# A change to a kernel

A Trainium2 kernel in raw Bass. Each change is traced through the code before it is run; then its result is given, and at the end why.

## The inputs

From the reference program:

~~~python
D_MODEL = 1024
BATCH = 1
SEQ = 256
DEPTH = 1
EPS = 1e-6
ROPE_THETA = 500000.0
Q_BLOCK = 128
MLA_HEADS = 8
MLA_Q_LORA = 256
MLA_KV_LORA = 128
MLA_NOPE = 64
MLA_ROPE = 32
MLA_V = 64
DSA_HEADS = 8
DSA_HEAD_DIM = 64
DSA_ROT = DSA_HEAD_DIM // 4
IDX_HEADS = 8
IDX_DIM = 64
IDX_ROT = IDX_DIM // 4
TOPK_MAX = 256
N_EXPERTS = 32
TOP_K = 4
D_FF = 1024
SWIGLU_LIMIT = 7.0
SWIGLU_ALPHA = 1.702
EXPERT_BLOCK = 256
IN_SPLITS = (MLA_Q_LORA, MLA_KV_LORA, MLA_ROPE,
             DSA_HEADS * DSA_HEAD_DIM, DSA_HEAD_DIM, DSA_HEAD_DIM,
             IDX_HEADS * IDX_DIM, IDX_DIM, IDX_HEADS,
             D_MODEL, D_MODEL)
D_IN = 256 + 128 + 32 + 512 + 64 + 64 + 512 + 64 + 8 + D_MODEL + D_MODEL
kernel_name = 'hybrid_mla_dsa_gated_moe_block'
_drawn_inputs = setup_inputs
def setup_inputs(seed: int = 0) -> dict:
    key = jax.random.key(seed)
    ks = jax.random.split(key, 20)
    f32 = jnp.float32
    L = DEPTH
    def nrm(k, shape, scale):
        return jax.random.normal(k, shape, f32) * scale
    def gain(k, shape):
        return 1.0 + 0.1 * jax.random.normal(k, shape, f32)
    return {
        'x': nrm(ks[0], (BATCH, SEQ, D_MODEL), 1.0),
        'positions': jnp.tile(jnp.arange(SEQ, dtype=jnp.int32)[None, :], (BATCH, 1)),
        'attn_norm_g': gain(ks[1], (L, D_MODEL)),
        'w_in': nrm(ks[2], (L, D_MODEL, D_IN), D_MODEL ** -0.5),
        'mla_q_norm_g': gain(ks[3], (L, MLA_Q_LORA)),
        'mla_w_uq': nrm(ks[4], (L, MLA_Q_LORA, MLA_HEADS * (MLA_NOPE + MLA_ROPE)), MLA_Q_LORA ** -0.5),
        'mla_kv_norm_g': gain(ks[5], (L, MLA_KV_LORA)),
        'mla_w_ukv': nrm(ks[6], (L, MLA_KV_LORA, MLA_HEADS * (MLA_NOPE + MLA_V)), MLA_KV_LORA ** -0.5),
        'w_branch_mla': nrm(ks[7], (L, MLA_HEADS * MLA_V, D_MODEL), (MLA_HEADS * MLA_V) ** -0.5),
        'w_branch_dsa': nrm(ks[8], (L, DSA_HEADS * DSA_HEAD_DIM, D_MODEL), (DSA_HEADS * DSA_HEAD_DIM) ** -0.5),
        'w_out': nrm(ks[9], (L, D_MODEL, D_MODEL), D_MODEL ** -0.5),
        'ffn_norm_g': gain(ks[10], (L, D_MODEL)),
        'router_w': nrm(ks[11], (L, D_MODEL, N_EXPERTS), D_MODEL ** -0.5),
        'router_b': nrm(ks[12], (L, N_EXPERTS), 0.01),
        'w_gate_up': nrm(ks[13], (L, N_EXPERTS, D_MODEL, 2 * D_FF), D_MODEL ** -0.5),
        'b_gate_up': nrm(ks[14], (L, N_EXPERTS, 2 * D_FF), 0.02),
        'w_down': nrm(ks[15], (L, N_EXPERTS, D_FF, D_MODEL), D_FF ** -0.5),
        'b_down': nrm(ks[16], (L, N_EXPERTS, D_MODEL), 0.02),
        'final_norm_g': gain(ks[17], (D_MODEL,)),
    }
def setup_inputs(seed=0):
    import zlib
    import numpy as np
    out = dict(_drawn_inputs(seed))
    spreads = {}
    factors = {'b_gate_up': 5.161, 'b_down': 5.973}
    for name, (base, spread) in spreads.items():
        noise = np.random.default_rng([zlib.crc32(name.encode()), seed]).standard_normal(out[name].shape)
        drawn = base * np.exp(spread * noise) if base else spread * noise
        out[name] = __import__('jax').numpy.asarray(drawn.astype(out[name].dtype))
    for name, factor in factors.items():
        out[name] = (out[name] * factor).astype(out[name].dtype)
    return out
~~~

## The kernel

This version passes the check below. Parts that the changes do not touch are left out, as marked.

~~~python
from contextlib import ExitStack
import numpy as np
import concourse.bass as bass
from concourse import mybir
ALU = mybir.AluOpType
ACT = mybir.ActivationFunctionType
AXX = mybir.AxisListType.X
F32 = mybir.dt.float32
F32R = mybir.dt.float32r
I32 = mybir.dt.int32
P = 128
TOKENS, D = 256, 1024
TT = TOKENS // P
EPS = 1e-6
# ... lines 15 to 20 stand in the diff
HD, ROT = 64, 16
TOPK = min(256, TOKENS // 4)
GATES_AT = Q_LORA + KV_LORA + ROPE + 2 * HEADS * HD + 3 * HD + HEADS
D_IN = GATES_AT + 2 * D
# ... lines 25 to 28 left out
EXPERTS, EXP_K, FF = 32, 4, 1024
LIMIT, ALPHA = 7.0, 1.702
SLOTS = 64
CHUNKS = TOKENS // SLOTS
TABLE = EXPERTS * (CHUNKS + 1)
KC = D // P
BLK = 512
UNIT = KC * BLK
HALF = BLK // 2
RING = 6
FRONT_UNITS = 13
GU_UNITS, DN_UNITS = 4, 2
UNITS = GU_UNITS + DN_UNITS
SLOTS_W = 2 * UNITS
PARTS = {7: 2, 8: 2, 9: 4, 10: 2, 11: 4}
ORDER = (6, 7, 1, 8, 2, 3, 4, 9, 10, 5, 0, 11)
Z_UNITS = [[(C_QI, 512)], [(C_KB, 128), (C_KI, HD + HEADS)], [(C_QB, 512)], [(0, C_QB)]]
BATCHES = [(0, (0, 1, 2, 3)), (0, (4, 5, 6, 7)),
# ... lines 47 to 53 stand in the diff
CONST = {"ident": P, "ones": P, "slot": P, "before": P, "causal": P, "invfreq": ROPE // 2}
CONST_AT = {}
for _name, _n in CONST.items():
    CONST_AT[_name] = sum(CONST[k] for k in CONST_AT)
KEPT = CONST_AT["before"]
def constants():
    r = np.arange(P)
    part = {
        "ident": np.eye(P),
        "before": (r[:, None] < r[None, :]),
        "ones": np.ones((P, P)),
        "slot": np.broadcast_to(r[None, :] % SLOTS, (P, P)),
# ... lines 66 to 70 left out
def build(nc, x, positions, attn_norm_g, w_in, mla_q_norm_g, mla_w_uq, mla_kv_norm_g, mla_w_ukv,
# ... lines 72 to 75 left out
    with ctx:
        def sb(name, shape, dt=F32, scope=ctx):
            return scope.enter_context(nc.sbuf_tensor(name, shape, dt))
        def sem(name):
            return ctx.enter_context(nc.semaphore(name))
        cst = sb("cst", [P, KEPT])
        xs = sb("x_res", [P, TT, D])
        bias_gu = sb("bias_gu", [P, EXPERTS, 16])
        stat = sb("stat", [P, 16])
        posc = sb("posc", [P, TT, TABLE])
        gates = sb("gates", [P, TT, TABLE])
        n_items = sb("n_items", [P, 2], I32)
        g_tok = sb("g_tok", [P, 2, 4])
        def fb(name, shape, dt=F32):
            return sb(name, shape, dt, front)
# ... lines 91 to 111 left out
        pick = fb("pick", [P, 3, TOKENS])
        allow = fb("allow", [P, TT, TOKENS])
# ... lines 114 to 117 left out
        mlaT = fb("mlaT", [P, 4, TOKENS])
        dsaT = fb("dsaT", [P, 4, TOKENS])
        sgT = fb("sgT", [P, KC, 2, TOKENS])
        hT = fb("hT", [P, KC, TOKENS])
        x1T = fb("x1T", [P, KC, TOKENS])
        x1T_flat = x1T[:, :, :].rearrange("p c t -> p (c t)")
        bgu = x1T_flat[0:EXPERTS, :]
        qmT = x1T_flat[0:QK, :].rearrange("p (h t) -> p h t", h=HEADS)
        bd = fb("bd", [P, D])
        sq = fb("sq", [P, D])
        rstd_row = sq[:, BLK:BLK + TOKENS]
# ... lines 129 to 135 stand in the diff
        g_q = fb("g_q", [P, 2])
        g_kv = fb("g_kv", [P, 1])
        pos_i = fb("pos_i", [P, TT], I32)
        pos_f = fb("pos_f", [P, TT])
# ... lines 140 to 144 left out
        top8 = fb("top8", [P, TT, 8])
# ... lines 146 to 148 left out
        rw = fb("rw", [P, KC, EXPERTS])
        rb = fb("rb", [P, EXPERTS])
# ... lines 151 to 161 left out
        final_g = raw[:, ORDER[0], 0:D]
        B = [ctx.enter_context(nc.psum_tensor(f"bank{i}", [P, BLK], F32)) for i in range(8)]
        ZB, TB, SB, VB = B[0:2], B[2:4], B[4:6], B[6:8]
        TURN = TB + SB
        IDX_BANKS = (SB, TB, SB)
        ACC, GU, PREP, DN = B[0:4], B[4:6], B[6], B[7]
        def const(name, rows=P):
            a = CONST_AT[name]
            if a < KEPT:
                return cst[0:rows, a:a + CONST[name]]
            return cst2[0:rows, a - KEPT:a - KEPT + CONST[name]]
        ident = const("ident")
        x_in = [sem(f"x_in{t}") for t in range(TT)]
        cst_in = sem("cst_in")
        cst2_in = sem("cst2_in")
# ... lines 177 to 183 stand in the diff
        raw_in = [sem(f"raw_in{i}") for i in range(SLOTS_W)]
        out_done = sem("out_done")
        act_step = sem("act_step")
        dve_step = sem("dve_step")
# ... lines 188 to 243 left out
        wo_ps = sem("wo_ps")
        x1_ok = sem("x1_ok")
        f_sq = sem("f_sq")
        f_ms = sem("f_ms")
        f_rt = sem("f_rt")
        x1T_ps = sem("x1T_ps")
        x1T_ok = sem("x1T_ok")
        x1T_last = sem("x1T_last")
        rw_ok = sem("rw_ok")
        lg_ps = sem("lg_ps")
        lg_mx = sem("lg_mx")
        lg_ex = sem("lg_ex")
        sel_ok = sem("sel_ok")
# ... lines 257 to 262 stand in the diff
        hot_ok = sem("hot_ok")
        gated_ok = sem("gated_ok")
        gath_ps = sem("gath_ps")
        gath_ev = sem("gath_ev")
# ... lines 267 to 306 left out
        U_UP, U_G, U_BR, U_WO = 4, 5, 9, 11
# ... lines 308 to 346 left out
            def step(ins):
                n[0] += 1
                ins.then_inc(signal, 1)
                eng.wait_ge(signal, n[0])
# ... lines 351 to 353 left out
        def _(sp):
            sp.dma_start(cst[:, :], consts[:, 0:KEPT]).then_inc(cst_in, 16)
            sp.dma_start(xs[:, 0, :], x[0, 0:P, :]).then_inc(x_in[0], 16)
            def load_front(n):
# ... lines 358 to 360 left out
                if n == 0:
                    c0, w = Z_UNITS[0][0]
                    for k, landed in enumerate((z_half, done)):
                        cs = slice(4 * k, 4 * k + 4)
                        sp.dma_start(unit3(0, w)[:, cs, :], w_in_v[:, cs, c0:c0 + w]).then_inc(landed, 16)
                elif n == 1:
                    at = 0
                    for c0, w in Z_UNITS[1]:
                        sp.dma_start(unit3(1, 200)[:, :, at:at + w], w_in_v[:, :, c0:c0 + w]).then_inc(done, 16)
                        at += w
                elif n < 4:
                    c0, w = Z_UNITS[n][0]
                    sp.dma_start(unit3(n, w), w_in_v[:, :, c0:c0 + w]).then_inc(done, 16)
# ... lines 374 to 376 left out
                elif n < U_BR:
                    c0 = GATES_AT + (n - U_G) * BLK
                    sp.dma_start(unit3(n), w_in_v[:, :, c0:c0 + BLK]).then_inc(done, 16)
                elif n < U_WO:
                    sp.dma_start(br_w[n - U_BR], w_br_v[n - U_BR]).then_inc(done, 16)
                else:
                    c0 = (n - U_WO) * BLK
                    sp.dma_start(unit3(n), w_out_v[:, :, c0:c0 + BLK]).then_inc(done, 16)
# ... lines 385 to 388 left out
            load_front(0)
            sp.dma_start(xs[:, 1, :], x[0, P:2 * P, :]).then_inc(x_in[1], 16)
            load_front(1)
# ... lines 392 to 399 stand in the diff
            sp.dma_start(g_tok[:, :, :], ffn_norm_g[0].rearrange("(h p c) -> p h c", h=2, c=4)).then_inc(bd_in, 16)
            for q in range(4):
                sp.dma_start(bd[q * EXPERTS:(q + 1) * EXPERTS, :], b_down[0]).then_inc(bd_in, 16)
# ... lines 403 to 409 left out
            used_up(sp, 7)
            load_gate_up(0, 2, ORDER[2])
            sp.wait_ge(s_mx, 12)
# ... lines 413 to 418 stand in the diff
            load_gate_up(1, 2, ORDER[6])
            load_gate_up(1, 3, ORDER[7])
            sp.wait_ge(br_ok, 2 * KC)
# ... lines 422 to 426 left out
            sp.wait_ge(lg_ps, 2)
            load_gate_up(2, 1, ORDER[11])
            def load_round(j, last):
                even = sp.snap((2 * j) % EXPERTS)
                odd = sp.snap((2 * j + 1) % EXPERTS)
                even_last = sp.snap((2 * j + (EXPERTS - 1)) % EXPERTS)
                even_next = sp.snap((2 * j + 2) % EXPERTS)
# ... lines 434 to 436 left out
                def load_parts(k, src):
                    sp.wait_ge(used, SLOTS_W * j + (k + 1 - SLOTS_W))
                    n = PARTS.get(k, 1)
                    for c in range(n):
                        at = slice(c * UNIT // n, (c + 1) * UNIT // n)
                        done = part_in[k][c] if c < n - 1 else raw_in[ORDER[k]]
                        sp.dma_start(raw[:, ORDER[k], at], src(at)).then_inc(done, 16)
# ... lines 444 to 471 left out
            sp.dma_start(out[0, 0:P, 0:BLK], xs[:, 0, 0:BLK]).then_inc(out_done, 16)
# ... lines 473 to 476 left out
        def _(pe):
            def gemm(o, lhs, rhs, n, start=True):
                for c in range(n):
                    mm = pe.matmul(o, lhs(c), rhs(c), start=start and c == 0, stop=c == n - 1)
                return mm
            def turned(o, src):
                return pe.transpose(o, src, ident)
# ... lines 484 to 489 left out
            def turn_x(t):
                pe.wait_ge(x_in[t], 16)
                for c in range(KC):
                    tr = turned(B[2 + 2 * t + c // 4][:, (c % 4) * P:(c % 4 + 1) * P], xs[:, t, c:D:KC])
# ... lines 494 to 642 left out
            def turn_probs(b):
# ... lines 644 to 646 left out
                for m in range(4):
                    at = (m % 2) * 2 + m // 2 if b >= 8 else m
                    tr = turned(TB[b % 2][:, at * P:(at + 1) * P], prob[:, b % 2, m * P:(m + 1) * P])
                tr.then_inc(pT_ps, 1)
            def values(b):
                t, heads = BATCHES[b]
                pe.wait_ge(pT_ok, b + 1)
                for kt in range(t + 1):
                    for n, h in enumerate(heads):
                        m = n * (t + 1) + kt
                        half = V_DIM * (h % 2)
                        mm = pe.matmul(VB[t][half:half + V_DIM, (h // 2) * P:(h // 2 + 1) * P], v_ml[:, kt, h, :],
                                       probT[:, b % 2, m * P:(m + 1) * P], start=kt == 0, stop=kt == t)
                mm.then_inc(pv_ps, 1)
            def pair_values(b):
# ... lines 662 to 665 left out
                at = (heads[0] // 2) * P
                for kt in range(t + 1):
                    for k in range(2):
                        mm = pe.matmul(VB[t][V_DIM * k:V_DIM * (k + 1), at:at + n], z_kv[:, kt, HD:2 * HD],
                                       probT[:, (b + k) % 2, kt * n:(kt + 1) * n], start=kt == 0, stop=kt == t)
                        if kt == t:
                            mm.then_inc(pv_ps, 1)
# ... lines 673 to 687 left out
            def branch(i, mc):
                o = (mlaT, dsaT)[i]
                return gemm(SB[mc % 2][:, i * TOKENS:(i + 1) * TOKENS],
# ... lines 691 to 699 left out
            for mc in range(KC):
                if mc >= 2:
                    pe.wait_ge(br_ok, 2 * (mc - 1) - 1)
                    branch(0, mc)
                branch(1, mc).then_inc(br_ps, 1)
            landed_front(pe, U_WO)
# ... lines 706 to 756 stand in the diff
                        mm = pe.matmul(PREP[half * SLOTS:(half + 1) * SLOTS, :], onehot[:, t, :],
                                       xs[:, t, half * BLK:(half + 1) * BLK], start=t == 0, stop=t == TT - 1)
                mm.then_inc(gath_ps, 1)
            def turn_tokens(i):
                pe.wait_ge(gath_ev, i + 1)
                for c in range(4):
                    tr = turned(PREP[:, c * P:(c + 1) * P], ev[:, c:BLK:4])
                tr.then_inc(xT_ps, 1)
# ... lines 765 to 770 stand in the diff
            pairs = pe.value_load(n_items[0:1, 1:2], min_val=EXPERTS // 2 - 2, max_val=EXPERTS * CHUNKS // 2 - 2) + 2
            def turn_scatter(i):
                pe.wait_ge(gated_ok, i + 1)
                for t in range(TT):
                    tr = turned(PREP[:, t * P:(t + 1) * P], gated[:, t, :])
                tr.then_inc(sc_ps, 1)
            def scatter(i):
                pe.wait_ge(sc_ok, i + 1)
                pe.wait_ge(dn_ev, i + 1)
                for t in range(TT):
                    for half in range(2):
                        rows = slice(half * SLOTS, (half + 1) * SLOTS)
                        mm = pe.matmul(ACC[2 * t + half][:, :], scat[rows, t * P:(t + 1) * P], ev[rows, :],
                                       start=False, stop=True, skip_group_check=True)
                    mm.then_inc(scat_ps, 1)
            def start_sums():
                pe.wait_ge(gT_ok, 1)
                pe.wait_ge(bd_in, 16 * 5)
                for t in range(TT):
                    for n in range(2):
                        rows = slice((2 * t + n) * EXPERTS, (2 * t + n + 1) * EXPERTS)
                        mm = pe.matmul(ACC[2 * t + n][:, :], gateT[rows, t * P:(t + 1) * P], bd[rows, n * BLK:(n + 1) * BLK],
                                       start=True, stop=True)
                mm.then_inc(sums_ok, 1)
            def gate_up(j, odd, u, parted=False):
# ... lines 796 to 803 left out
                last = u == GU_UNITS - 1
                for k in range(2):
                    b, c = u // 2, 2 * (u % 2) + k
                    for pair in range(2):
                        if parted:
                            landed_part(pe, j, place, 2 * k + pair)
                        for half in range(2):
                            at = k * 2 * FF + pair * FF + half * BLK
                            mm = pe.matmul(GU[pair][half * SLOTS:(half + 1) * SLOTS, :], xT[:, c, b, :],
                                           w[:, at:at + BLK], start=u == 0 and k == 0, stop=last and k == 1)
                        if last and k == 1 and pair == 0:
                            mm.then_inc(glu_ps, 1)
                mm.then_inc(used, 1)
            def down(j, odd, u, parted=False, chunks=range(4)):
# ... lines 818 to 823 left out
                for c in chunks:
                    if parted:
                        landed_part(pe, j, place, c)
                    for half in range(2):
                        at = c * D + half * BLK
                        mm = pe.matmul(DN[half * SLOTS:(half + 1) * SLOTS, :], actT[:, c, u, :], w[:, at:at + BLK],
# ... lines 830 to 832 left out
            def last_down(j, u, chunks):
# ... lines 834 to 837 left out
                for c in chunks:
                    landed_part(pe, j, place, c)
                    for q, bank in enumerate(GU):
                        for half in range(2):
                            at = c * D + half * BLK + q * HALF
                            mm = pe.matmul(bank[half * SLOTS:(half + 1) * SLOTS, 0:HALF], xT[:, c, u, :], w[:, at:at + HALF],
# ... lines 844 to 921 left out
        def _(act):
# ... lines 923 to 979 left out
            act.copy(stat[:, 6:7], stat[:, 10:11]).then_inc(c_sq, 1)
            act.wait_ge(c_ms, 1)
            act.activation(stat[:, 7:11], stat[:, 7:11], ACT.Sqrt).then_inc(c_rt, 1)
# ... lines 983 to 986 left out
            for t in range(TT):
                act.wait_ge(up_ps, 2 * t + 1)
                q_flat = q_ml[:, t, :, :].rearrange("p h d -> p (h d)")
                act.activation(q_flat[:, 0:BLK], SB[0][:, :], ACT.Copy, scale=stat[:, 11 + t:12 + t]).then_inc(up_a, 1)
                act.activation(q_flat[:, BLK:768], SB[1][:, 0:256], ACT.Copy, scale=stat[:, 11 + t:12 + t]).then_inc(up_a, 1)
                act.wait_ge(up_ps, 2 * t + 2)
                for j in range(2):
                    src = VB[j][:, :].rearrange("p (h d) -> p h d", h=4)
                    act.activation(k_ml[:, t, 4 * j:4 * j + 4, 0:NOPE], src[:, :, 0:NOPE], ACT.Copy,
                                   scale=stat[:, 13 + t:14 + t]).then_inc(up_a, 1)
            gate_evac()
            for j in range(4):
                act.wait_ge(mT_ps, 2 * j + 1)
                act.copy(qmT[:, 2 * j:2 * j + 2, :].rearrange("p h t -> p (h t)"), TURN[2 * j % 4][0:QK, :]).then_inc(mq_ok, 1)
# ... lines 1001 to 1009 left out
            def out_of(b):
                if b % 6 in (1, 5):
# ... lines 1012 to 1014 left out
                    act.copy(to[:, :, t * P:(t + 1) * P], VB[t][:, :].rearrange("p (j q) -> p j q", j=4)).then_inc(pv_ok, 1)
            exps(0)
            for b in range(12):
# ... lines 1018 to 1024 left out
                    gate_evac()
                act.wait_ge(pT_ps, b + 1)
                act.copy(probT[:, b % 2, :], TB[b % 2][:, :]).then_inc(pT_ok, 1)
            out_of(11)
# ... lines 1029 to 1058 stand in the diff
                act.wait_ge(sc_ps, i + 1)
                act.copy(scat, PREP[:, 0:TOKENS]).then_inc(sc_ok, 1)
            def glu_out(i):
                act.wait_ge(glu_ps, i + 1)
                if not isinstance(i, int) or i > 0:
                    act.wait_ge(act_ok, i)
                act.copy(ev_gu[:, 0, :], GU[0][:, :]).then_inc(glu_ev, 1)
            def sigmoid(i):
                act.wait_ge(glu_ok, i + 1)
                act.activation(sig, glu, ACT.Sigmoid, scale=ALPHA).then_inc(sig2_ok, 1)
            def down_out(down_done):
                act.wait_ge(used, down_done)
                act.copy(ev[:, :], DN[:, :]).then_inc(dn_ev, 1)
# ... lines 1072 to 1092 left out
            act.copy(ev[:, 0:HALF], GU[0][:, 0:HALF]).then_inc(dn_ev, 1)
            act.wait_ge(used, UNITS * items)
            act.copy(ev[:, HALF:BLK], GU[1][:, 0:HALF]).then_inc(dn_ev, 1)
            def squared(t, n):
                act.activation(raw[:, ORDER[10 + n], t * BLK:(t + 1) * BLK], ACC[2 * t + n][:, :], ACT.Square,
                               scale=D ** -0.5, accum_out=stat[:, 7 + 2 * t + n:8 + 2 * t + n]).then_inc(y_sq, 1)
            def y_root(t):
                act.wait_ge(y_half, t + 1)
                act.wait_ge(y_sq, 2 * t + 2)
                act.activation(stat[:, 4 + t:5 + t], stat[:, 8 + 2 * t:9 + 2 * t], ACT.Sqrt,
                               bias=stat[:, 2 + t:3 + t]).then_inc(y_rt, 1)
            def scaled(t, n):
                at = slice(n * BLK, (n + 1) * BLK)
                act.wait_ge(fin_r, t + 1)
                act.wait_ge(yg_ok, 2 * t + 2)
                act.activation(xs[:, t, at], xs[:, t, at], ACT.Copy, scale=stat[:, t:t + 1]).then_inc(o_act, 1)
# ... lines 1109 to 1119 left out
            for n in range(2):
                at = slice(n * BLK, (n + 1) * BLK)
# ... lines 1122 to 1124 left out
        def _(dve):
# ... lines 1126 to 1139 left out
            dve.memset(stat[:, 14:15], 1.0).then_inc(one_ok, 1)
            dve.wait_ge(g_in_in, 16)
            def hidden(t):
                for k in range(2):
                    dve.wait_ge(hT_ps, 2 * t + k + 1)
                    dve.tensor_tensor(hT[:, 4 * k:4 * k + 4, t * P:(t + 1) * P], B[2 + 2 * t + k][:, :].rearrange("p (c n) -> p c n", c=4),
                                      g_in[:, 4 * k:4 * k + 4].unsqueeze(2).to_broadcast([P, 4, P]), ALU.mult).then_inc(hT_ok, 1)
            def x_rstd(t):
                dve.wait_ge(x_sq, t + 1)
                dve.tensor_scalar(stat[:, 2 + t:3 + t], stat[:, t:t + 1], 1.0 / D, EPS, ALU.mult, ALU.add).then_inc(x_ms, 1)
                dve.wait_ge(x_rt, t + 1)
                dve.reciprocal(stat[:, t:t + 1], stat[:, 4 + t:5 + t]).then_inc(x_rs, 1)
                dve.wait_ge(x_rs, t + 1)
                dve.tensor_scalar(diag[:, t, :], ident, stat[:, t:t + 1], None, ALU.mult).then_inc(diag_ok, 1)
# ... lines 1154 to 1159 left out
            for t in range(TT):
                dve.tensor_scalar(ang[:, 1, t, :], const("invfreq"), pos_f[:, t:t + 1], None, ALU.mult)
                last = dve.tensor_scalar(ang[:, 0, t, :], const("invfreq"), pos_f[:, t:t + 1], None, ALU.mult)
# ... lines 1163 to 1169 left out
            for _ in range(3):
                part = float((np.float32(rest).view(np.uint32) & np.uint32(0xFFFFF000)).view(np.float32))
                rest -= part
                step(dve.scalar_tensor_tensor(out=ang[:], in0=turns[:], scalar=-part, in1=ang[:], op0=ALU.mult, op1=ALU.add))
            step(dve.tensor_scalar(ang[:, 0], ang[:, 0], float(np.pi / 2), None, ALU.add))
# ... lines 1175 to 1178 left out
            dve.tensor_copy(rstd_row, B[6][:, 0:TOKENS]).then_inc(row_ok, 1)
# ... lines 1180 to 1183 left out
            step(rotate(z_kv[:, :, 2 * HD:3 * HD].unsqueeze(2)[:, :, :, 0:ROT], 1, ROT // 2, 2))
            step(dve.tensor_scalar(w_idx[:, :, :], z_kv[:, :, 3 * HD:3 * HD + HEADS], HEADS ** -0.5, None, ALU.mult))
            step(dve.tensor_copy(kk[:, :, :, :], z_kv[:, :, 2 * HD:3 * HD].unsqueeze(2).to_broadcast([P, TT, 2, HD])))
            rotate(z_qi[:, :, :].rearrange("p t (h d) -> p t h d", h=HEADS)[:, :, :, 0:ROT], HEADS, ROT // 2, 2).then_inc(qi_rot, 1)
# ... lines 1188 to 1195 stand in the diff
                dve.wait_ge(idx_rl, b + 1)
                for m, h in enumerate(heads):
                    src = prob[:, b % 2, m * w:(m + 1) * w]
                    if h == 0:
                        ins = dve.tensor_scalar(score[:, t, 0:w], src, w_idx[:, t, h:h + 1], None, ALU.mult)
                    else:
                        ins = dve.scalar_tensor_tensor(out=score[:, t, 0:w], in0=src, scalar=w_idx[:, t, h:h + 1],
                                                       in1=score[:, t, 0:w], op0=ALU.mult, op1=ALU.add)
# ... lines 1204 to 1207 left out
            for t in range(TT):
                last = dve.tensor_tensor(score[:, t, t * P:(t + 1) * P], score[:, t, t * P:(t + 1) * P], const("causal"), ALU.add)
            step(last)
            def topk():
                for t in range(TT):
# ... lines 1213 to 1221 left out
                    thr = top8[:, t, 7:8]
# ... lines 1223 to 1233 left out
            dve.tensor_scalar(stat[:, 9:11], stat[:, 9:11], 1.0 / KV_LORA, EPS, ALU.mult, ALU.add).then_inc(c_ms, 1)
            for c in range(2):
                dve.wait_ge(c_ps, 1)
                last = dve.tensor_scalar(c_qT[:, c, :], TB[0][:, c * TOKENS:(c + 1) * TOKENS], g_q[:, c:c + 1], None, ALU.mult)
            last.then_inc(c_ok, 1)
            dve.wait_ge(c_ps, 2)
            dve.tensor_scalar(c_kvT[:, :], TB[1][:, 0:TOKENS], g_kv[:, 0:1], None, ALU.mult).then_inc(c_ok, 1)
            dve.wait_ge(c_rt, 1)
            dve.reciprocal(stat[:, 11:15], stat[:, 7:11]).then_inc(c_rs, 1)
# ... lines 1243 to 1246 left out
            for t in range(TT):
                dve.wait_ge(up_ps, 2 * t + 2)
                dve.wait_ge(up_a, 4 * t + 4)
                for j in range(2):
                    src = VB[j][:, :].rearrange("p (h d) -> p h d", h=4)
                    dve.tensor_scalar(v_ml[:, t, 4 * j:4 * j + 4, :], src[:, :, NOPE:NOPE + V_DIM],
                                      stat[:, 13 + t:14 + t], None, ALU.mult).then_inc(up_d, 1)
# ... lines 1254 to 1257 left out
            def masked(b):
                t, heads = (BATCHES + PAIR_BATCHES)[b]
                w, n = P * (t + 1), len(heads)
                scale = (QK if b < 6 else HD) ** -0.5
# ... lines 1262 to 1277 left out
            def normalised(b):
# ... lines 1279 to 1282 left out
                step(dve.reciprocal(den[:, b % 2, 0:n], den[:, b % 2, 0:n]))
                dve.tensor_tensor(pr, pr, den[:, b % 2, 0:n].unsqueeze(2).to_broadcast([P, n, w]), ALU.mult).then_inc(p_ok, 1)
# ... lines 1285 to 1293 left out
            for mc in range(KC):
                dve.wait_ge(br_ps, mc + 1)
                dve.wait_ge(sig_ok, mc // 2 + 1)
                sg = sgT[:, mc, :, :].rearrange("p a t -> p (a t)")
# ... lines 1298 to 1354 stand in the diff
                                            stat[:, t:t + 1], ALU.is_equal, ALU.mult)
                hot.then_inc(hot_ok, 1)
            def weigh_tokens(i):
                for t in range(TT):
                    gd = dve.tensor_scalar(gated[:, t, :], const("slot"), posc[:, t, bass.ds(i, 1)],
# ... lines 1360 to 1366 stand in the diff
            step(dve.tensor_reduce(r_s[:, 0, 0:1], r_s[:, 0, 1:4], AXX, ALU.add))
            dve.tensor_scalar(n_items[:, 0:1], r_s[:, 0, 0:1], float(EXPERTS - 2), None, ALU.add)
            dve.tensor_scalar(n_items[:, 1:2], r_s[:, 0, 0:1], 0.5, float(EXPERTS // 2 - 2), ALU.mult, ALU.add).then_inc(n_ok, 1)
            dve.wait_ge(n_ok, 1)
            items = dve.value_load(n_items[0:1, 0:1], min_val=EXPERTS - 2, max_val=EXPERTS * CHUNKS - 2) + 2
# ... lines 1372 to 1374 left out
            def tokens_in(i):
                dve.wait_ge(xT_ps, i + 1)
                dve.tensor_tensor(xT[:, :, :, :], PREP[:, :].rearrange("p (c h s) -> p c h s", c=4, h=2),
                                  g_tok[:, :, :].rearrange("p h c -> p c h").unsqueeze(3).to_broadcast([P, 4, 2, SLOTS]),
                                  ALU.mult).then_inc(xT_ok, 1)
            def activate(i, last=False):
                e = i % EXPERTS if isinstance(i, int) else dve.snap(i % EXPERTS)
                def add_bias(pair):
                    dve.wait_ge(turn_ps, 2 * i + (pair + 1))
                    dve.tensor_tensor(gub[:, pair, :].rearrange("p (j s) -> p j s", s=SLOTS),
                                      GU[pair][:, :].rearrange("p (j s) -> p j s", s=SLOTS),
                                      bias_gu[:, bass.ds(e, 1), 8 * pair:8 * pair + 8].rearrange("p a j -> p (a j)")
                                      .unsqueeze(2).to_broadcast([P, 8, SLOTS]), ALU.add).then_inc(bias_ok, 1)
# ... lines 1388 to 1401 left out
                dve.scalar_tensor_tensor(out=lin, in0=lin, scalar=1.0, in1=glu, op0=ALU.add, op1=ALU.mult).then_inc(prod_ok, 1)
# ... lines 1403 to 1419 left out
            for t in range(TT):
                for n in range(2):
                    at = slice(n * BLK, (n + 1) * BLK)
# ... lines 1423 to 1522 left out
~~~

## The check

Each version is built for the chip and then run in the instruction-level simulator with its race detector on. The run must end, and the outputs must be finite and agree with the reference within bounds. A version can fail by a data race, a semaphore race, a deadlock, NaN or inf, wrong values, a read of memory that it has not written, or a refusal by the build. The simulator fills memory that was never written with NaN and refuses most reads of bytes that still belong to an earlier tile.

## Change 1, to the kernel above

~~~diff
--- before.py
+++ after.py
@@ -15,6 +15,7 @@
 THETA = 500000.0
 NEG = -1.0e30
 REMOVED = -3.0e38
+ABSENT = 3.0e38
 HEADS = 8
 Q_LORA, KV_LORA, NOPE, ROPE, V_DIM = 256, 128, 64, 32, 64
 QK = NOPE + ROPE
@@ -47,7 +48,7 @@
            (1, (0, 1)), (1, (2, 3)), (1, (4, 5)), (1, (6, 7))]
 PAIR_BATCHES = [(0, (0, 2, 4, 6)), (0, (1, 3, 5, 7)),
                 (1, (0, 2)), (1, (1, 3)), (1, (4, 6)), (1, (5, 7))]
-WARM = (4, 10, 6, 4)
+WARM = (2, 4, 3, 4)
 GATES_IDX = (2,)
 GATES_ATT = (0, 1, 2, 3, 4, 5, 6, 7, 8, 9, 10)
 GATES_FIRST = (6, 8, 10)
@@ -129,7 +130,9 @@
         z_kv = sq[:, 0:TT * 200].rearrange("p (t n) -> p t n", t=TT)
         gateT = fb("gateT", [P, BLK])
         cst2 = fb("cst2", [P, SLOTS + SLOTS + 2 * P])
-        lg, r_a, r_b, sel, gate, pm = (fb(f"route{k}", [P, TT, EXPERTS]) for k in range(6))
+        lg, r_a, r_b, gate, pm = (fb(f"route{k}", [P, TT, EXPERTS]) for k in range(5))
+        selx = fb("selx", [P, 1 + TT, EXPERTS])
+        sel = selx[:, 1:1 + TT, :]
         r_s = fb("r_s", [P, TT, 4])
         g_in = fb("g_in", [P, KC])
         g_ffn = fb("g_ffn", [P, KC])
@@ -177,7 +180,8 @@
         early_in = sem("early_in")
         g_in_in = sem("g_in_in")
         small_in = sem("small_in")
-        SMALL = 16 * 6
+        SMALL = 16 * 4
+        router_in = sem("router_in")
         bd_in = sem("bd_in")
         final_in = sem("final_in")
         part_in = {k: [sem(f"part_in{k}_{c}") for c in range(n - 1)] for k, n in PARTS.items()}
@@ -257,6 +261,8 @@
         gate_ok = sem("gate_ok")
         gates_ok = sem("gates_ok")
         pos_ps = sem("pos_ps")
+        tot_ps = sem("tot_ps")
+        zero_ok = sem("zero_ok")
         gT_ps = sem("gT_ps")
         gT_ok = sem("gT_ok")
         n_ok = sem("n_ok")
@@ -392,8 +398,6 @@
             sp.dma_start(bgu, b_gate_up[0]).then_inc(small_in, 16)
             sp.dma_start(g_q[:, :], mla_q_norm_g[0].rearrange("(p c) -> p c", c=2)).then_inc(small_in, 16)
             sp.dma_start(g_kv[:, :], mla_kv_norm_g[0].rearrange("(p c) -> p c", c=1)).then_inc(small_in, 16)
-            sp.dma_start(rw[:, :, :], router_w[0].rearrange("(p c) n -> p c n", c=KC)).then_inc(small_in, 16)
-            sp.dma_start(g_ffn[:, :], ffn_norm_g[0].rearrange("(p c) -> p c", c=KC)).then_inc(small_in, 16)
             sp.dma_start(rb[:, :], router_b[0].partition_broadcast(P)).then_inc(small_in, 16)
             load_front(2)
             load_front(3)
@@ -413,6 +417,9 @@
             load_gate_up(0, 3, ORDER[3])
             used_up(sp, 8)
             load_gate_up(1, 0, ORDER[4])
+            sp.dma_start(rw[:, :, :], router_w[0].rearrange("(c p) n -> p c n", p=P)).then_inc(router_in, 16)
+            for c in range(KC):
+                sp.dma_start(g_ffn[:, c:c + 1], ffn_norm_g[0, c * P:(c + 1) * P].rearrange("(p a) -> p a", a=1)).then_inc(router_in, 16)
             used_up(sp, 9)
             load_gate_up(1, 1, ORDER[5])
             used_up(sp, 10)
@@ -706,51 +713,59 @@
             landed_front(pe, U_WO + 1)
             pe.wait_ge(g_ok, 16)
             pe.wait_ge(pT_ok, 12)
-            def project(t, n):
-                for c in range(KC):
+            def project(t, n, chunks=range(KC)):
+                for c in chunks:
                     if t == 0 and n == 0:
                         pe.wait_ge(br_ok, 2 * (c + 1))
                     mm = pe.matmul(B[2 * t + n][:, :], mT[:, c, t * P:(t + 1) * P], unit3(U_WO + n)[:, c, :],
                                    start=c == 0, stop=c == KC - 1)
-                mm.then_inc(wo_ps, 1)
-            def turn_x1(t):
-                pe.wait_ge(x1_ok, 2 * t + 2)
-                for c in range(KC):
-                    tr = turned(B[4 + 2 * t + c // 4][:, (c % 4) * P:(c % 4 + 1) * P], xs[:, t, c:D:KC])
-                    if c % 4 == 3:
-                        tr.then_inc(x1T_ps, 1)
-            def logits(t):
-                gemm(B[3 * t][:, 0:EXPERTS], lambda c: x1T[:, c, t * P:(t + 1) * P],
-                     lambda c: rw[:, c, :], KC).then_inc(lg_ps, 1)
+                if KC - 1 in chunks:
+                    mm.then_inc(wo_ps, 1)
+            def turn_x1(t, chunks, bank):
+                pe.wait_ge(x1_ok, 2 * t + chunks[0] // 4 + 1)
+                for k, c in enumerate(chunks):
+                    tr = turned(bank[:, k * P:(k + 1) * P], xs[:, t, c * P:(c + 1) * P])
+                tr.then_inc(x1T_ps, 1)
+            def logits(t, chunks=range(KC)):
+                for c in chunks:
+                    mm = pe.matmul(B[t][:, 0:EXPERTS], x1T[:, c, t * P:(t + 1) * P], rw[:, c, :], start=c == 0, stop=c == KC - 1)
+                if KC - 1 in chunks:
+                    mm.then_inc(lg_ps, 1)
             def stay_warm(n):
                 for _ in range(n):
-                    pe.matmul(B[1][:, 0:P], const("ones"), ident, start=True, stop=True)
+                    pe.matmul(B[2][:, 0:P], const("ones"), ident, start=True, stop=True)
             project(0, 0)
             project(0, 1)
-            project(1, 0)
-            turn_x1(0)
-            project(1, 1)
+            project(1, 0, range(4))
+            turn_x1(0, range(4), B[4])
+            turn_x1(0, range(4, 8), B[5])
+            project(1, 0, range(4, 8))
+            project(1, 1, range(4))
+            turn_x1(1, range(4), B[6])
             pe.wait_ge(x1T_ok, 2)
             pe.wait_ge(rw_ok, 1)
             logits(0)
+            project(1, 1, range(4, 8))
+            pe.wait_ge(x1T_ok, 3)
+            logits(1, range(4))
+            turn_x1(1, range(4, 6), B[7])
+            turn_x1(1, range(6, 8), B[5])
             stay_warm(WARM[0])
-            turn_x1(1)
-            pe.wait_ge(x1T_ok, 3)
             pe.wait_ge(x1T_last, 1)
-            logits(1)
+            logits(1, range(4, 6))
+            pe.wait_ge(x1T_ok, 4)
+            logits(1, range(6, 8))
             stay_warm(WARM[1])
-            pe.wait_ge(sel_ok, TT)
             ones, before = const("ones"), const("before")
             pe.wait_ge(cst2_in, 16)
-            pe.matmul(B[7][:, 0:32], before, sel[:, 0, :], start=True, stop=True)
-            pe.matmul(B[7][:, 32:64], ones, sel[:, 0, :], start=True, stop=False)
-            pe.matmul(B[7][:, 32:64], before, sel[:, 1, :], start=False, stop=True)
-            pe.matmul(B[7][:, 64:96], ones, sel[:, 0, :], start=True, stop=False)
-            pe.matmul(B[7][:, 64:96], ones, sel[:, 1, :], start=False, stop=True).then_inc(pos_ps, 1)
-            pe.wait_ge(gates_ok, 1)
+            pe.wait_ge(zero_ok, 1)
+            pe.wait_ge(sel_ok, TT)
+            pe.matmul(B[7][:, 0:64], ones, selx[:, 0:2, :].rearrange("p t e -> p (t e)"), start=True, stop=False)
+            pe.matmul(B[7][:, 0:64], before, selx[:, 1:3, :].rearrange("p t e -> p (t e)"), start=False, stop=True)\
+                .then_inc(pos_ps, 1)
             for t in range(TT):
-                tr = turned(B[2][:, t * P:(t + 1) * P], gates[:, t, 0:P])
-            tr.then_inc(gT_ps, 1)
+                mm = pe.matmul(B[4][:, 0:EXPERTS], ones, sel[:, t, :], start=t == 0, stop=t == TT - 1)
+            mm.then_inc(tot_ps, 1)
             def gather():
                 for t in range(TT):
                     for half in range(2):
@@ -765,6 +780,10 @@
             stay_warm(WARM[2])
             pe.wait_ge(hot_ok, 1)
             gather()
+            pe.wait_ge(gates_ok, 1)
+            for t in range(TT):
+                tr = turned(B[3][:, t * P:(t + 1) * P], gates[:, t, 0:P])
+            tr.then_inc(gT_ps, 1)
             turn_tokens(0)
             stay_warm(WARM[3])
             pe.wait_ge(n_ok, 1)
@@ -1029,30 +1048,36 @@
             for mc in range(0, KC, 2):
                 act.wait_ge(sg_ok, KC + mc + 2)
                 act.activation(sgT[:, mc:mc + 2, :, :], sgT[:, mc:mc + 2, :, :], ACT.Sigmoid).then_inc(sig_ok, 1)
-            def x1T_out(j):
-                t, a = j // 2, (j % 2) * 4
-                act.wait_ge(x1T_ps, j + 1)
-                act.copy(x1T[:, a:a + 4, t * P:(t + 1) * P], B[4 + j][:, :].rearrange("p (c t) -> p c t", c=4)).then_inc(x1T_ok, 1)
-            for t in range(TT):
-                act.wait_ge(x1_ok, 2 * t + 2)
-                step(act.activation(sq[:, :], xs[:, t, :], ACT.Square, accum_out=stat[:, t:t + 1]))
-                act.copy(stat[:, 6:7], stat[:, t:t + 1]).then_inc(f_sq, 1)
-                if t == 1:
-                    x1T_out(2)
+            def x1T_out(j, t, c0, n, bank):
+                act.wait_ge(x1T_ps, j)
+                act.copy(x1T[:, c0:c0 + n, t * P:(t + 1) * P], bank[:, 0:n * P].rearrange("p (c t) -> p c t", c=n)).then_inc(x1T_ok, 1)
+            def x1_root(t):
                 act.wait_ge(f_ms, t + 1)
                 act.activation(stat[:, 4 + t:5 + t], stat[:, 2 + t:3 + t], ACT.Sqrt).then_inc(f_rt, 1)
-                if t == 0:
-                    x1T_out(0)
-                    x1T_out(1)
+            def x1_square(t, n):
+                act.wait_ge(x1_ok, 2 * t + n + 1)
+                at = slice(n * BLK, (n + 1) * BLK)
+                act.activation(sq[:, at], xs[:, t, at], ACT.Square, scale=D ** -0.5,
+                               accum_out=stat[:, 7 + 2 * t + n:8 + 2 * t + n]).then_inc(f_sq, 1)
+            x1_square(0, 0)
+            x1_square(0, 1)
+            x1T_out(1, 0, 0, 4, B[4])
+            x1T_out(2, 0, 4, 4, B[5])
+            x1_root(0)
+            x1_square(1, 0)
+            x1T_out(3, 1, 0, 4, B[6])
+            x1_square(1, 1)
+            x1T_out(5, 1, 6, 2, B[5])
+            x1_root(1)
             for t in range(TT):
                 act.wait_ge(lg_mx, t + 1)
                 act.activation(r_b[:, t, :], lg[:, t, :], ACT.Exp, bias=r_s[:, t, 0:1]).then_inc(lg_ex, 1)
-            act.wait_ge(gT_ps, 1)
-            act.copy(gateT[:, 0:TOKENS], B[2][:, 0:TOKENS]).then_inc(gT_ok, 1)
             def tokens_out(i):
                 act.wait_ge(gath_ps, i + 1)
                 act.copy(ev[:, :], PREP[:, :]).then_inc(gath_ev, 1)
             tokens_out(0)
+            act.wait_ge(gT_ps, 1)
+            act.copy(gateT[:, 0:TOKENS], B[3][:, 0:TOKENS]).then_inc(gT_ok, 1)
             act.wait_ge(n_ok, 1)
             items = act.value_load(n_items[0:1, 0:1], min_val=EXPERTS - 2, max_val=EXPERTS * CHUNKS - 2) + 2
             def scatter_out(i):
@@ -1188,8 +1213,6 @@
             dve.wait_ge(bgu_ps, 1)
             dve.tensor_copy(bias_gu[:, :, :], B[7][:, :].rearrange("p (j e) -> p e j", e=EXPERTS)).then_inc(bgu_ok, 1)
             dve.wait_ge(small_in, SMALL)
-            dve.tensor_tensor(rw[:, :, :], rw[:, :, :], g_ffn[:, :].unsqueeze(2).to_broadcast([P, KC, EXPERTS]),
-                              ALU.mult).then_inc(rw_ok, 1)
             for b in range(6):
                 t, heads = PAIR_BATCHES[b]
                 w = P * (t + 1)
@@ -1298,57 +1321,49 @@
                 dve.tensor_tensor(sg, sg, SB[mc % 2][:, :], ALU.mult).then_inc(br_ok, 1)
                 dve.wait_ge(br_ok, 2 * mc + 1)
                 dve.tensor_tensor(mT[:, mc, :], sg[:, 0:TOKENS], sg[:, TOKENS:2 * TOKENS], ALU.add).then_inc(br_ok, 1)
-            def residual(t):
-                for n in range(2):
-                    dve.wait_ge(wo_ps, 2 * t + n + 1)
-                    at = slice(n * BLK, (n + 1) * BLK)
-                    dve.tensor_tensor(xs[:, t, at], xs[:, t, at], B[2 * t + n][:, :], ALU.add).then_inc(x1_ok, 1)
+            dve.wait_ge(router_in, 16 * (KC + 1))
+            dve.tensor_tensor(rw[:, :, :], rw[:, :, :], g_ffn[:, :].unsqueeze(2).to_broadcast([P, KC, EXPERTS]),
+                              ALU.mult).then_inc(rw_ok, 1)
+            dve.memset(selx[:, 0, :], 0.0).then_inc(zero_ok, 1)
+            def residual(t, n):
+                dve.wait_ge(wo_ps, 2 * t + n + 1)
+                at = slice(n * BLK, (n + 1) * BLK)
+                dve.tensor_tensor(xs[:, t, at], xs[:, t, at], B[2 * t + n][:, :], ALU.add).then_inc(x1_ok, 1)
             def mean(t):
-                dve.wait_ge(f_sq, t + 1)
-                dve.tensor_scalar(stat[:, 2 + t:3 + t], stat[:, t:t + 1], 1.0 / D, EPS, ALU.mult, ALU.add).then_inc(f_ms, 1)
+                dve.wait_ge(f_sq, 2 * t + 2)
+                dve.tensor_scalar(stat[:, 2 + t:3 + t], stat[:, 7 + 2 * t:8 + 2 * t], stat[:, 8 + 2 * t:9 + 2 * t], EPS,
+                                  ALU.add, ALU.add).then_inc(f_ms, 1)
             def root(t):
                 dve.wait_ge(f_rt, t + 1)
                 step(dve.reciprocal(stat[:, t:t + 1], stat[:, 4 + t:5 + t]))
             def route(t):
-                step(dve.scalar_tensor_tensor(out=lg[:, t, :], in0=B[3 * t][:, 0:EXPERTS],
+                dve.wait_ge(lg_ps, t + 1)
+                step(dve.scalar_tensor_tensor(out=lg[:, t, :], in0=B[t][:, 0:EXPERTS],
                                               scalar=stat[:, t:t + 1], in1=rb[:, :], op0=ALU.mult, op1=ALU.add))
                 step(dve.max(top8[:, t, :], lg[:, t, :]))
+                step(dve.memset(top8[:, t, EXP_K:8], ABSENT))
                 dve.tensor_scalar(r_s[:, t, 0:1], top8[:, t, 0:1], -1.0, None, ALU.mult).then_inc(lg_mx, 1)
-                thr = top8[:, t, EXP_K - 1:EXP_K]
-                dve.tensor_scalar(sel[:, t, :], lg[:, t, :], thr, 0.0, ALU.is_gt, ALU.add, accum_out=r_s[:, t, 1:2])
-                step(dve.tensor_scalar(r_a[:, t, :], lg[:, t, :], thr, None, ALU.is_equal))
-                dve.tensor_tensor_scan(pm[:, t, :], r_a[:, t, :], r_a[:, t, :], 0.0, ALU.add, ALU.max)
-                step(dve.tensor_scalar(r_s[:, t, 1:2], r_s[:, t, 1:2], -1.0, float(EXP_K), ALU.mult, ALU.add))
-                step(dve.scalar_tensor_tensor(out=r_a[:, t, :], in0=pm[:, t, :], scalar=r_s[:, t, 1:2], in1=r_a[:, t, :],
-                                              op0=ALU.is_le, op1=ALU.mult))
-                dve.tensor_tensor(sel[:, t, :], sel[:, t, :], r_a[:, t, :], ALU.add).then_inc(sel_ok, 1)
-            residual(0)
+                step(dve.match_replace(r_a[:, t, :], top8[:, t, :], lg[:, t, :], REMOVED))
+                dve.tensor_scalar(sel[:, t, :], r_a[:, t, :], REMOVED, None, ALU.is_equal).then_inc(sel_ok, 1)
+            residual(0, 0)
+            residual(0, 1)
             mean(0)
             root(0)
-            residual(1)
+            residual(1, 0)
+            route(0)
+            residual(1, 1)
             dve.wait_ge(x1T_ps, 4)
-            dve.tensor_copy(x1T[:, 4:8, P:2 * P], B[7][:, :].rearrange("p (c t) -> p c t", c=4)).then_inc(x1T_last, 1)
+            dve.tensor_copy(x1T[:, 4:6, P:2 * P], B[7][:, 0:2 * P].rearrange("p (c t) -> p c t", c=2)).then_inc(x1T_last, 1)
             mean(1)
-            dve.wait_ge(lg_ps, 1)
-            route(0)
             root(1)
-            dve.wait_ge(lg_ps, 2)
             route(1)
+            def positions_of(c):
+                return dve.tensor_scalar(posc[:, :, c * EXPERTS:(c + 1) * EXPERTS], pm[:, :, :], -1.0 - SLOTS * c, None, ALU.add)
             dve.wait_ge(sel_ok, TT)
-            dve.wait_ge(lg_ex, TT)
-            step(dve.tensor_tensor(r_b[:, :, :], r_b[:, :, :], sel[:, :, :], ALU.mult))
-            step(dve.tensor_reduce(r_s[:, :, 2:3], r_b[:, :, :], AXX, ALU.add))
-            step(dve.reciprocal(r_s[:, :, 3:4], r_s[:, :, 2:3]))
-            dve.tensor_tensor(gate[:, :, :], r_b[:, :, :], r_s[:, :, 3:4].to_broadcast([P, TT, EXPERTS]), ALU.mult).then_inc(gate_ok, 1)
-            dve.wait_ge(gate_ok, 1)
-            dve.tensor_copy(gates[:, :, :].rearrange("p t (c e) -> p t c e", e=EXPERTS),
-                            gate[:, :, :].unsqueeze(2).to_broadcast([P, TT, CHUNKS + 1, EXPERTS])).then_inc(gates_ok, 1)
             dve.wait_ge(pos_ps, 1)
             step(dve.scalar_tensor_tensor(out=pm[:, :, :], in0=B[7][:, 0:64].rearrange("p (t e) -> p t e", t=TT), scalar=1.0,
-                                          in1=sel[:, :, :], op0=ALU.add, op1=ALU.mult))
-            for c in range(CHUNKS + 1):
-                last = dve.tensor_scalar(posc[:, :, c * EXPERTS:(c + 1) * EXPERTS], pm[:, :, :], -1.0 - SLOTS * c, None, ALU.add)
-            step(last)
+                                          in1=sel, op0=ALU.add, op1=ALU.mult))
+            step(positions_of(0))
             def pick_tokens(i):
                 for t in range(TT):
                     hot = dve.tensor_scalar(onehot[:, t, :], const("slot")[:, 0:SLOTS], posc[:, t, bass.ds(i, 1)],
@@ -1360,7 +1375,20 @@
                                            gates[:, t, bass.ds(i, 1)], ALU.is_equal, ALU.mult)
                 gd.then_inc(gated_ok, 1)
             pick_tokens(0)
-            step(dve.tensor_reduce(r_s[:, 0, 0:1], B[7][:, 64:96], AXX, ALU.max))
+            dve.wait_ge(lg_ex, TT)
+            step(dve.tensor_tensor(r_b[:, :, :], r_b[:, :, :], sel, ALU.mult))
+            step(dve.tensor_reduce(r_s[:, :, 2:3], r_b[:, :, :], AXX, ALU.add))
+            step(dve.reciprocal(r_s[:, :, 3:4], r_s[:, :, 2:3]))
+            dve.tensor_tensor(gate[:, :, :], r_b[:, :, :], r_s[:, :, 3:4].to_broadcast([P, TT, EXPERTS]), ALU.mult).then_inc(gate_ok, 1)
+            dve.wait_ge(gate_ok, 1)
+            dve.tensor_copy(gates[:, :, :].rearrange("p t (c e) -> p t c e", e=EXPERTS),
+                            gate[:, :, :].unsqueeze(2).to_broadcast([P, TT, CHUNKS + 1, EXPERTS])).then_inc(gates_ok, 1)
+            dve.wait_ge(gates_ok, 1)
+            for c in range(1, CHUNKS + 1):
+                last = positions_of(c)
+            step(last)
+            dve.wait_ge(tot_ps, 1)
+            step(dve.tensor_reduce(r_s[:, 0, 0:1], B[4][:, 0:EXPERTS], AXX, ALU.max))
             for c in range(1, CHUNKS):
                 last = dve.tensor_scalar(r_s[:, 0, c:c + 1], r_s[:, 0, 0:1], float(SLOTS * c), float(EXPERTS), ALU.is_gt, ALU.mult)
             step(last)
~~~

### Trace

1. Hunks in order.
- `ABSENT = 3.0e38`, and `WARM` is shortened.
- `sel` becomes a view of `selx` [P,3,32]; the route tensors go from six to five.
- `SMALL` goes from 96 to 64; `router_in`, `tot_ps` and `zero_ok` are new.
- The SP loads of `rw` and `g_ffn` move later and take layout `(c p)`.
- PE: split `project`, `turn_x1`, `logits` over B0–B7; positions in B7, totals in B4, gate transposes in B3 after the gather.
- ACT: half-row squares into `stat[7:11]`, reordered `x1T_out`, and the `gateT` copy after `tokens_out(0)`.
- DVE: `rw` scaling moved; new `residual`, `mean`, `route`; positions before gates.

2. Loads. The printed increments of `small_in` are now `bgu`, `g_q`, `g_kv` and `rb`: 4·16 = 64 = `SMALL`. `router_in` gets one `rw` load plus eight column loads, 144, and DVE waits for `16 * (KC + 1)` = 144. The wait asks for the whole total, so partial DMA increments cannot satisfy it early. Each `g_ffn[:, c:c+1]` receives 128 floats, one per partition.

3. Can SP reach these loads before DVE needs them? They follow `used_up(sp, 8)`, a gate unit. DVE waits after the branch loop, whose `sig_ok` needs every `sg_ok`, so unit 8 has been consumed by then. The loads precede `used_up(sp, 9)` and `sp.wait_ge(br_ok, 2 * KC)`. No cycle appears among the printed lines.

4. Layout. `turned(bank[...], xs[:, t, c * P:(c + 1) * P])` puts feature c·128+p on partition p. `rw` under `"(c p) n -> p c n"` and `g_ffn[:, c]` use the same numbering. The gather still reads `xs` by its own stride with `g_tok`, which is independent of this. The numbers agree.

5. `project` and residual handshake. PE order: (0,0) in B0, (0,1) in B1, (1,0) chunks 0–3 in B2. Then the transposes need `x1_ok` 1 and 2. DVE supplies both from `wo_ps` 1 and 2. PE finishes B2, `wo_ps` = 3, puts half of (1,1) into B3, then waits `x1_ok` 3. DVE reaches `residual(1, 0)` only after `mean(0)` and `root(0)`. Those need `f_sq` 2 and `f_rt` 1 from ACT, which first runs `x1T_out(1...)` and `x1T_out(2...)`; `x1T_ps` 1 and 2 are already issued by PE. This advances.

6. Second part. PE issues the B6 transpose, `x1T_ps` 3, waits `x1T_ok` 2 and `rw_ok`, and `logits(0)` gives `lg_ps` 1. DVE `route(0)` needs only `lg_ps` 1. PE finishes B3, `wo_ps` 4, waits `x1T_ok` 3. ACT gets `x1_ok` 3, squares, and copies B6. DVE does `residual(1, 1)`, `x1_ok` 4. PE transposes chunks 4–5 to B7 (`x1T_ps` 4) and 6–7 to B5 (`x1T_ps` 5). DVE copies B7, `x1T_last`. ACT copies B5, `x1T_ok` 4. `logits(1)` ends with `lg_ps` 2. No engine waits for its own later instruction.

7. Is a bank overwritten under a reader?
- B4 and B5 were last read by the branch multiplies; `project(0, 0)` waits `br_ok` up to 16.
- B0 for `logits(0)` and B1 for `logits(1)`: `x1_ok` 1 and 2 were waited for.
- B5 reuse: `x1T_ok` 2, which includes the ACT read of B5.
- `stay_warm` in B2: `x1_ok` 3 covers its reader.
- B7 positions: `x1T_last`. B4 totals: `x1T_ok`. B6 gather: `x1T_ok` 3. B3 gate transposes: `x1_ok` 4.
- `B6` and `B7` as VB: their readers produce `mlaT` and `dsaT`, consumed by the branches; the waits themselves are in left-out lines.

8. Do the split accumulation groups survive? The Trainium skill's PSUM page says a `first_mm` matmul clears bits across its whole bank on the quadrants written. Groups stay open in B2, B3 and B1. The intervening writes go to B4/B5, to B6 and B0, and to B7, B5 and B2 respectively, and B2's group is finished by the last of these. No open group is cleared. The B7 position group is one 64-column group with `start` then `stop`.

9. Squares. `accum_out` fills columns 7,8 then 9,10; `scale=D ** -0.5` gives x²/D, so `mean` adds the two halves and EPS correctly. `f_sq` 2 can come only from the first two squares, since `x1_square(1, 0)` is behind `x1_root(0)` and `f_ms` 1. That same wait orders rewriting `sq[:, 0:512]` against the first square; `x1_square(1, 1)` likewise follows. The pointer scalar plus immediate in `mean` is a legal scalar pair, all in one quadrant. `root` writes `stat[:, t]` itself before `route` reads it, and steps.

10. Selection. `dve.max` is stepped, `top8[4:8]` becomes ABSENT under a step, and `match_replace` marks four entries of `lg` as REMOVED. ABSENT matches no finite logit, and both constants fit fp32. `is_equal` REMOVED yields exactly four ones. Could `r_a` be read early? `step(dve.match_replace(...))` closes that. ACT's exponent bias `r_s[:, t, 0:1]` is signalled by `lg_mx`.

11. Positions. `ones`·[0, sel0] + `before`·[sel0, sel1] gives before·sel0 for tile 0 and ones·sel0 + before·sel1 for tile 1, as the removed five matmuls did. The zero block is written by `dve.memset(selx[:, 0, :], 0.0)` and PE waits `zero_ok`; `sel_ok` covers the rest, and `cst2_in` is kept. Totals in B4 equal the old columns 64:96.

12. Moved tail. `pick_tokens(0)` needs only column 0 of `posc`, which `step(positions_of(0))` finishes. PE gathers on `hot_ok`, then waits `gates_ok`; DVE reaches gates after `lg_ex` 2, which ACT issues before `tokens_out(0)`. ACT evacuates the gather, `gath_ev`, then waits `gT_ps`, which PE sends before `turn_tokens(0)`. No circle. `gT_ok` still precedes `start_sums`' overwrite of B3.

13. Does overwriting `r_s[:, 0, 0:1]` race ACT's bias read? `dve.wait_ge(lg_ex, TT)` is earlier in DVE order. `r_s` columns 2 and 3 are finished under `gate_ok`. The B4 total is read before `n_ok`, and PE waits `n_ok` before using GU = B4.

14. Space. The route area grows from 384 to 5·64+96 = 416 floats, 128 bytes a partition. The allocations around it, and any sharing of `ev` or the raw slots with front buffers, stand in left-out lines, so a total cannot be formed. The SP waits near `lg_ps` 2 are partly unseen too; `wo_ps` 4 still comes before `lg_ps` 2.

15. Weighing. No fault is established. The riskiest access is the second transpose into B5 while ACT may still be evacuating its first content; `pe.wait_ge(x1T_ok, 2)` closes it. The remaining doubt is memory sharing in the unseen lines. The forecast is a pass.

Verdict before the run: it passes the check (chance of passing: 83 in 100).

### Result

The version passed the check. It also gave the right result on a Trainium2 chip.

## Why change 1 passed

A near version failed with a data race:

~~~text
PsumBankConflict: PSUM bank conflict (core 0): PE WRITE(bank2) and the earlier Activation READ(bank2) both use PSUM bank 2, partitions 0-31, and nothing orders them: the earlier instruction is Activation instruction #132 and engine PE is only synchronized with Activation instructions through #131.
Prior Instruction I-2068 : ACT TensorCopy wait:S[gT_ps]>=1 out=[dt.float32@gateT_set:[[512, 128], [1, 256]]] in=[dt.float32@bank2_set:[[512, 128], [1, 256]]]  update:S[gT_ok]++1
[cut]
~~~

From that version to this one:

~~~diff
--- before.py
+++ after.py
@@ -783,5 +783,5 @@
             pe.wait_ge(gates_ok, 1)
             for t in range(TT):
-                tr = turned(B[2][:, t * P:(t + 1) * P], gates[:, t, 0:P])
+                tr = turned(B[3][:, t * P:(t + 1) * P], gates[:, t, 0:P])
             tr.then_inc(gT_ps, 1)
             turn_tokens(0)
@@ -1078,5 +1078,5 @@
             tokens_out(0)
             act.wait_ge(gT_ps, 1)
-            act.copy(gateT[:, 0:TOKENS], B[2][:, 0:TOKENS]).then_inc(gT_ok, 1)
+            act.copy(gateT[:, 0:TOKENS], B[3][:, 0:TOKENS]).then_inc(gT_ok, 1)
             act.wait_ge(n_ok, 1)
             items = act.value_load(n_items[0:1, 0:1], min_val=EXPERTS - 2, max_val=EXPERTS * CHUNKS - 2) + 2
~~~

The easiest place to break was the gate transpose, because the change moves the warm-up matmuls to bank 2: `pe.matmul(B[2][:, 0:P], const("ones"), ident, start=True, stop=True)`. After the transposes, PE runs `turn_tokens(0)` and then `stay_warm(WARM[3])`, four matmuls into bank 2. Before them PE waits `gath_ev` 1, which ACT raises in `tokens_out(0)`. ACT's `gateT` copy comes after that, so nothing makes the warm-ups wait for the copy.

In the near version this copy read `B[2]`. The message fits: ACT `TensorCopy` waiting on `gT_ps` is #132, and PE is synchronized only through #131, likely the gather evacuation. The PE instruction is not named; it is likely a warm-up matmul.

Here `turned(B[3][:, t * P:(t + 1) * P], gates[:, t, 0:P])` and the matching copy use bank 3. PE's next printed write there is in `start_sums`, behind `pe.wait_ge(gT_ok, 1)`. Before the change, gates used `B[2]` and warm-ups `B[1]`, so the banks differed.

The PSUM skill page gives the rule: two engines must not access one bank and quadrant at once. The message reports that rule as a conflict. No chip run of the near version is shown.

The trace in hindsight. The forecast was right. Step 12 decides it: "`gT_ok` still precedes `start_sums`' overwrite of B3". Step 7 placed `stay_warm` in B2 but tested only the residual reader, and no step set `stay_warm(WARM[3])` against the `gateT` copy. Step 15 ranked the B5 reuse highest; the near run points to bank 2.

Step 5, "from ACT, which first runs `x1T_out(1...)`", is false for `f_sq` 2: both squares precede those copies, and only `f_rt` 1 follows them. Step 11, "as the removed five matmuls did", is wrong in number: three made positions, two made totals. Step 4, "The gather still reads `xs` by its own stride", is false: the gather reads contiguous half-rows of `xs`, and the stride of four is in `turn_tokens`, on `ev[:, c:BLK:4]`; the independence it claims still holds.

Steps 3, 7 and 14 leaned partly on left-out lines. The pass settles the sharing and space doubts for this build and run.

To carry over. When filler matmuls move to another PSUM bank, or a transpose moves among them, check every later filler write against the other engine's read of that bank, and find a PE wait that covers that read itself, not an earlier instruction of the same engine.
